# A change to a kernel

A Trainium2 kernel in raw Bass. Each change is traced through the code before it is run; then its result is given, and at the end why.

## The inputs

From the reference program:

~~~python
D_MODEL = 1024
BATCH = 1
SEQ = 256
DEPTH = 1
D_MIX = D_MODEL
GLA_HEADS = 4
GLA_HEAD_V = (D_MIX // 2) // GLA_HEADS
GLA_HEAD_K = GLA_HEAD_V // 2
GLA_GATE_RANK = 16
GLA_GATE_TAU = 16.0
GLA_CHUNK = 64
MOBA_HEADS = 4
MOBA_HEAD_DIM = (D_MIX - GLA_HEADS * GLA_HEAD_V) // MOBA_HEADS
MOBA_BLOCK = 256
MOBA_TOPK = 3
MOBA_QUERY_GROUP = 8
ROPE_THETA = 10000.0
D_FF = -(-8 * D_MODEL // (3 * 256)) * 256
EPS = 1e-6
GLA_QK = GLA_HEADS * GLA_HEAD_K
GLA_V = GLA_HEADS * GLA_HEAD_V
MOBA_W = MOBA_HEADS * MOBA_HEAD_DIM
IN_SIZES = (GLA_QK, GLA_QK, GLA_V, GLA_V, GLA_GATE_RANK, MOBA_W, MOBA_W, MOBA_W)
IN_OFFSETS = tuple(int(o) for o in np.cumsum((0,) + IN_SIZES))
D_IN_PROJ = IN_OFFSETS[-1]
kernel_name = "hymba_gla_moba_hybrid_block"
_drawn_inputs = setup_inputs
def setup_inputs(seed: int = 0) -> dict:
    key = jax.random.key(seed)
    ks = jax.random.split(key, 16)
    f32 = jnp.float32
    nrm = lambda k, shape, fan: jax.random.normal(k, shape, f32) * (fan ** -0.5)
    gain = lambda k, shape: 1.0 + 0.02 * jax.random.normal(k, shape, f32)
    x = jax.random.normal(ks[0], (BATCH, SEQ, D_MODEL), f32)
    offsets = jax.random.randint(ks[1], (BATCH, 1), 0, 1024, dtype=jnp.int32)
    positions = (offsets + jnp.arange(SEQ, dtype=jnp.int32)[None, :]).astype(jnp.int32)
    return {
        "x": x,
        "positions": positions,
        "norm1_gain": gain(ks[2], (DEPTH, D_MODEL)),
        "w_in": nrm(ks[3], (DEPTH, D_MODEL, D_IN_PROJ), D_MODEL),
        "w_gate_up": nrm(ks[4], (DEPTH, GLA_GATE_RANK, GLA_QK), GLA_GATE_RANK),
        "b_gate": 0.1 * jax.random.normal(ks[5], (DEPTH, GLA_QK), f32),
        "gla_out_gain": gain(ks[6], (DEPTH, GLA_HEAD_V)),
        "moba_out_gain": gain(ks[7], (DEPTH, MOBA_HEAD_DIM)),
        "w_out": nrm(ks[8], (DEPTH, D_MIX, D_MODEL), D_MIX),
        "norm2_gain": gain(ks[9], (DEPTH, D_MODEL)),
        "w_ffn_gate": nrm(ks[10], (DEPTH, D_MODEL, D_FF), D_MODEL),
        "w_ffn_up": nrm(ks[11], (DEPTH, D_MODEL, D_FF), D_MODEL),
        "w_ffn_down": nrm(ks[12], (DEPTH, D_FF, D_MODEL), D_FF),
        "final_norm_gain": gain(ks[13], (D_MODEL,)),
    }
def setup_inputs(seed=0):
    import zlib
    import numpy as np
    out = dict(_drawn_inputs(seed))
    spreads = {}
    factors = {'b_gate': 3.565,
     'gla_out_gain': 7.518,
     'moba_out_gain': 4.533,
     'norm2_gain': 4.757,
     'final_norm_gain': 2.75}
    for name, (base, spread) in spreads.items():
        noise = np.random.default_rng([zlib.crc32(name.encode()), seed]).standard_normal(out[name].shape)
        drawn = base * np.exp(spread * noise) if base else spread * noise
        out[name] = __import__('jax').numpy.asarray(drawn.astype(out[name].dtype))
    for name, factor in factors.items():
        out[name] = (out[name] * factor).astype(out[name].dtype)
    return out
~~~

## The kernel

This version passes the check below. Parts that the changes do not touch are left out, as marked.

~~~python
from contextlib import ExitStack
import numpy as np
import concourse.bass as bass
from concourse import mybir
P = 128
SEQ, D = 256, 1024
T = SEQ // P
KC = D // P
HEADS = 4
DV = 128
DK = 64
PAIRS = HEADS // 2
# ... lines 13 to 18 left out
D_FF = 2816
# ... lines 20 to 23 left out
FF = 256
PHASES = D_FF // FF
UNIT = 2048
RAW, RING = 3, 6
# ... lines 28 to 30 left out
UNITS = PHASE0 + 3 * PHASES
LOOPED = (PHASES - 3) // 2
# ... lines 33 to 35 left out
SQUARE = 32
QUADS = P // SQUARE
TURNED, MOVED = (0, 1), (2, 3)
# ... lines 39 to 43 left out
ROOT_D = float(D) ** -0.5
# ... lines 45 to 59 left out
def phase_unit(j):
    return PHASE0 + 3 * j - (1 if j else 0)
def fill(u):
    return u // RAW
def build_block(nc, x, positions, norm1_gain, w_in, w_gate_up, b_gate, gla_out_gain, moba_out_gain,
# ... lines 65 to 69 left out
    with ExitStack() as ctx:
        def sb(name, shape, dt=f32):
            return ctx.enter_context(nc.sbuf_tensor(name, [P, *shape], dt))
        def sem(name):
            return ctx.enter_context(nc.semaphore(name))
        acc = ctx.enter_context(nc.psum_tensor("acc", [P, 4, 512], f32))
        aux = ctx.enter_context(nc.psum_tensor("aux", [P, 4, 512], f32))
# ... lines 77 to 79 left out
        x_sb = sb("x_sb", [T, D])
        aT_hi = sb("aT_hi", [KC, SEQ], f32r)
        aT_lo = sb("aT_lo", [KC, SEQ], f32r)
# ... lines 83 to 92 left out
        minus_half = sb("minus_half", [2 * HEADS])
# ... lines 94 to 101 left out
        ms_f = sb("ms_f", [len(X3_PARTS)])
        ms = sb("ms", [3, T])
        rstd = sb("rstd", [3, T])
# ... lines 105 to 119 left out
        reuse_d = sb("reuse_d", [1024])
# ... lines 121 to 124 left out
        low_w = reuse_d[:, 512:512 + KC * SQUARE].rearrange("p (k w n) -> p k w n", k=KC, n=RANK)
# ... lines 126 to 133 left out
        gain_rows = reuse_d[:, 0:P]
# ... lines 135 to 142 left out
        q_mid, k_mid = (reuse_c[:, 512 * i:512 * i + 512].rearrange("p (t n) -> p t n", t=T) for i in range(2))
        q_cum, k_end = (reuse_c[:, 1024 + QK * i:1024 + QK * (i + 1)] for i in range(2))
        gla_rows = reuse_c[:, 0:GLA_TILES * P].rearrange("p (n c i) -> p c n i", c=QUADS, i=SQUARE)
        gla_squares = reuse_f[:, 0:GLA_TILES * P].rearrange("p (c n i) -> p c n i", c=QUADS, i=SQUARE)
        squares = reuse_c[:, 0:1024]
        silu_g = reuse_c[:, 0:512].rearrange("p (t n) -> p t n", t=T)
        hiddenT = reuse_c[:, 1024:1536]
# ... lines 150 to 155 stand in the diff
        m_flat = reuse_d[:, :].rearrange("p (t n) -> p t n", t=T)
        m_rot = reuse_e[:, :].rearrange("p (w t h d) -> p w t h d", w=2, t=T, h=HEADS)
        s_0 = reuse_e[:, 0:512].rearrange("p (h k) -> p h k", h=HEADS)
        s_1 = reuse_e[:, 512:1536].rearrange("p (h k) -> p h k", h=HEADS)
        m_columns = reuse_a[:, :].rearrange("p (c n i) -> p c n i", c=QUADS, i=SQUARE)
        mT_q = reuse_f[:, 0:1024].rearrange("p (t h s) -> p t h s", t=T, h=HEADS)
        mT_k = reuse_f[:, 1024:2048].rearrange("p (h s) -> p h s", h=HEADS)
        m_rows = reuse_e[:, 0:1024].rearrange("p (n c i) -> p c n i", c=QUADS, i=SQUARE)
        m_squares = reuse_c[:, 0:1024].rearrange("p (c n i) -> p c n i", c=QUADS, i=SQUARE)
# ... lines 165 to 167 left out
        x2_squares = reuse_d[:, :].rearrange("p (t c k i) -> p t c k i", t=T, c=QUADS, i=SQUARE)
# ... lines 169 to 209 left out
        rstd_ready = sem("rstd_ready")
# ... lines 211 to 259 left out
        x2_squares_ready = sem("x2_squares_ready")
        x2T_by_act = sem("x2T_by_act")
        x2T_by_dve = sem("x2T_by_dve")
        x2T_in_psum = sem("x2T_in_psum")
        x2T_hi_ready = sem("x2T_hi_ready")
        x2T_lo_ready = sem("x2T_lo_ready")
        gu_in_psum = sem("gu_in_psum")
# ... lines 267 to 273 stand in the diff
        x3_ready = sem("x3_ready")
        x3_sums_ready = sem("x3_sums_ready")
        gained = sem("gained")
        partial_in_psum = sem("partial_in_psum")
        partial_added = sem("partial_added")
        ms_ready = sem("ms_ready")
        out0_left_ready = sem("out0_left_ready")
# ... lines 281 to 283 left out
        m_moves = nc.dram_tensor("m_moves", (P, QUADS, MOBA_TILES * SQUARE), f32).ap()
        block = ctx.enter_context(nc.Block())
        @block.sync
        def _(sp):
# ... lines 288 to 296 left out
            def load_unit(slot, parts, sems=None):
                for (dst, src), loaded in zip(parts, sems or (raw_loaded[slot],) * 2):
                    sp.dma_start(dst, src).then_inc(loaded, 16)
            def rows_unit(slot, w, row, n_rows, col, width, sems=None):
                buf = raw[:, slot, :].rearrange("p (k n) -> p k n", k=n_rows)
                half = n_rows // 2
                load_unit(slot, [(buf[:, h * half:(h + 1) * half, :],
                                  w[row + h * half * P:row + (h + 1) * half * P, col:col + width]
                                  .rearrange("(k p) n -> p k n", p=P)) for h in range(2)], sems)
            def gate_up_unit(slot, j, h):
                buf = raw[:, slot, :].rearrange("p (k w n) -> p k w n", k=4, w=2)
                rows = slice(4 * P * h, 4 * P * (h + 1))
                load_unit(slot, [(buf[:, :, g, :], w[0, rows, bass.ds(j * FF, FF)].rearrange("(k p) n -> p k n", p=P))
                                 for g, w in enumerate((w_ffn_gate, w_ffn_up))])
            def down_unit(slot, j):
                buf = raw[:, slot, :].rearrange("p (k n) -> p k n", k=2)
                load_unit(slot, [(buf[:, k, :], w_ffn_down[0, bass.ds(j * FF + k * P, P), :]) for k in range(2)])
# ... lines 314 to 327 left out
            def columns_back(moved, moves, columns, landed):
                sp.wait_ge(moved, 16)
                for c in range(QUADS):
                    sp.dma_start(columns[SQUARE * c:SQUARE * (c + 1)].rearrange("p g n i -> p g (n i)"),
                                 moves[:, c, :].rearrange("(g j) n -> j g n", g=QUADS)).then_inc(landed, 16)
            in_units(RAW, RAW + 1)
            sp.wait_ge(up_zeroed, 1)
            for n in range(QUADS):
                sp.dma_start(w_up[n * SQUARE:n * SQUARE + RANK, :], w_gate_up[0]).then_inc(up_loaded, 16)
# ... lines 337 to 344 left out
            for n in range(OUT_UNITS):
                u = IN_UNITS + n
                raw_free(u)
                rows_unit(u % RAW, w_out[0], ((n + 2) % 4) * 2 * P, 2, 0, D)
            def ffn_units(j, u, slot, with_down=True):
                for h in range(2):
                    raw_free(u + h)
                    gate_up_unit((slot + h) % RAW, j, h)
                if with_down:
                    raw_free(u + 2)
                    down_unit((slot + 2) % RAW, j - 1)
            ffn_units(0, PHASE0, PHASE0, with_down=False)
            ffn_units(1, phase_unit(1), phase_unit(1))
            sp.wait_ge(x2_ready, 2 * T)
            sp.dma_start(gain_f, final_norm_gain.unsqueeze(0).to_broadcast([P, D])).then_inc(gain_f_loaded, 16)
            with sp.Fori(0, LOOPED) as i:
                for a in range(2):
                    ffn_units(i * 2 + (2 + a), i * 6 + phase_unit(2 + a), phase_unit(2 + a))
            ffn_units(PHASES - 1, phase_unit(PHASES - 1), phase_unit(PHASES - 1))
            raw_free(UNITS - 1)
            down_unit((UNITS - 1) % RAW, PHASES - 1)
            for ready, n, t, (lo, hi) in ((out0_left_ready, 1, 0, (0, 512)), (out0_right_ready, 1, 0, (512, D)),
                                          (out1_by_dve, 1, 1, OUT1_DVE[0]), (out1_by_dve, 2, 1, OUT1_DVE[1])):
                sp.wait_ge(ready, n)
                sp.dma_start(out[0, t * P:(t + 1) * P, lo:hi], out_sb[:, t, lo:hi]).then_inc(out_stored, 16)
            sp.wait_ge(out_stored, 16 * 5)
        @block.gpsimd
        def _(pool):
            n_seq = [0]
            def then(ins):
                n_seq[0] += 1
                ins.then_inc(pool_seq, 1)
                pool.wait_ge(pool_seq, n_seq[0])
            then(nc.gpsimd.memset(ident[:, :], 0.0))
# ... lines 379 to 390 left out
            then(nc.gpsimd.memset(minus_half[:, :], -0.5))
# ... lines 392 to 397 left out
            then(nc.gpsimd.affine_select(out=diagonal, in_=diagonal, compare_op=ALU.is_ge, fill=MASKED, base=0,
# ... lines 399 to 401 left out
            then(nc.gpsimd.memset(before_mid, -1.0 / TAU))
# ... lines 403 to 405 left out
            def wide_rstd(norm, t):
                pool.wait_ge(ss_ready, norm * T + t + 1)
                then(nc.gpsimd.tensor_scalar(ms[:, norm, t:t + 1], ss[:, norm, t:t + 1], 1.0 / D, EPS, ALU.mult, ALU.add))
                nc.gpsimd.tensor_tensor(rstd[:, norm, t:t + 1], ms[:, norm, t:t + 1], minus_half[:, 0:1],
                                        ALU.pow).then_inc(rstd_ready, 1)
            pool.wait_ge(low_loaded, 16)
            pool.wait_ge(gains_ready, 1)
            nc.gpsimd.tensor_tensor(low_w, low_raw[:, :, :].unsqueeze(2).to_broadcast(LOW_COPIES),
                                    gains[:, NORM1_ROW:NORM1_ROW + KC].unsqueeze(2).unsqueeze(3).to_broadcast(LOW_COPIES),
                                    ALU.mult).then_inc(low_w_ready, 1)
# ... lines 416 to 418 left out
            nc.gpsimd.memset(reuse_b[:, :], 0.0).then_inc(a_zeroed, 1)
            for group in range(2):
                pool.wait_ge(ms_h_ready, group + 1)
                nc.gpsimd.tensor_tensor(rstd_h[:, group, :], ms_h[:, group, :], minus_half[:, :],
                                        ALU.pow).then_inc(rstd_h_ready, 1)
            for t in range(T):
                wide_rstd(1, t)
            for n in range(2):
                pool.wait_ge(x3_sums_ready, n + 1)
                then(nc.gpsimd.tensor_scalar(ms_f[:, n:n + 1], ss_f[:, n:n + 1], ms_f[:, 0:1] if n else EPS, None, ALU.add))
# ... lines 429 to 434 stand in the diff
        def _(pe):
            def product(dst, k, t, right_hi, right_lo, first, last, left_hi=aT_hi, left_lo=aT_lo):
                tok = slice(t * P, (t + 1) * P)
                nc.tensor.matmul(dst, left_hi[:, k, tok], right_hi, start=first, stop=False)
                nc.tensor.matmul(dst, left_hi[:, k, tok], right_lo, start=False, stop=False)
                return nc.tensor.matmul(dst, left_lo[:, k, tok], right_hi, start=False, stop=last)
            def unit_ready(u):
                pe.wait_ge(hi_ready, u - EARLY + 1)
                pe.wait_ge(lo_ready, u - EARLY + 1)
            def weights(slot, width, k, lo=0, hi=None):
                hi = width if hi is None else hi
                return (w_hi[:, slot, k * width + lo:k * width + hi], w_lo[:, slot, k * width + lo:k * width + hi])
# ... lines 447 to 472 left out
            def first_row(k):
                right_hi, right_lo = weights(k // 4, 512, k % 4)
                toks = [slice(t * P, (t + 1) * P) for t in range(T)]
                pe.wait_ge(xT_hi_ready, k + 1)
                pe.wait_ge(first_hi_ready, k) if k else pe.wait_ge(row0_hi_ready, 1)
                for t in range(T):
                    nc.tensor.matmul(acc[:, t, :], aT_hi[:, k, toks[t]], right_hi, start=k == 0, stop=False)
                pe.wait_ge(first_lo_ready, k + 1)
                for t in range(T):
                    nc.tensor.matmul(acc[:, t, :], aT_hi[:, k, toks[t]], right_lo, start=False, stop=False)
                pe.wait_ge(xT_lo_ready, k + 1)
                for t in range(T):
                    last = nc.tensor.matmul(acc[:, t, :], aT_lo[:, k, toks[t]], right_hi, start=False, stop=k == KC - 1)
# ... lines 486 to 489 left out
            def gate_low():
                pe.wait_ge(low_w_ready, 1)
                pe.wait_ge(xT_raw_ready, KC // 2)
                for k in range(KC):
                    group = slice(k % QUADS * SQUARE, (k % QUADS + 1) * SQUARE)
                    last = nc.tensor.matmul(aux[group, 2, 0:SEQ], low_w[:, k, :, :].rearrange("p w n -> p (w n)"),
                                            xT_raw[k // 2][:, k % 2 * SEQ:(k % 2 + 1) * SEQ], start=k < QUADS, stop=k >= QUADS)
# ... lines 497 to 512 left out
            def transposes(bank, blocks):
                for n, src in enumerate(blocks):
                    last = nc.tensor.transpose(aux[:, bank, n * P:(n + 1) * P], src, ident[:, :])
                return last
            def logits():
                pe.wait_ge(lowT_ready, 1)
                pe.wait_ge(up_loaded, 16 * QUADS)
# ... lines 520 to 522 left out
            def cumulate():
# ... lines 524 to 527 left out
                for t, tri in enumerate((tri_rest, tri_cum)):
                    cols, dst = slice(t * QK, (t + 1) * QK), slice((1 - t) * QK, (2 - t) * QK)
# ... lines 530 to 537 left out
            def gla_scores():
                pe.wait_ge(glaT_ready, 1)
                for t in range(T):
                    for pair in range(PAIRS):
                        col = (t * PAIRS + pair) * P
                        for par in range(2):
                            rows = slice(par * DK, (par + 1) * DK)
# ... lines 545 to 576 left out
            def gla_updates():
                pe.wait_ge(block_ready, 10)
                pe.wait_ge(gla_ops_ready, 4)
                for pair in range(PAIRS):
                    for par in range(2):
                        h, rows = 2 * pair + par, slice(par * DK, (par + 1) * DK)
                        cols = slice(h * DV, (h + 1) * DV)
# ... lines 584 to 586 left out
            def gla_outputs():
                pe.wait_ge(a_ready, 2)
                pe.wait_ge(states_ready, 2)
                for t in range(T):
                    for h in range(HEADS):
                        cols = slice(h * DV, (h + 1) * DV)
# ... lines 593 to 604 left out
            def out_product(t, group, n):
                for k in range(4):
                    u = IN_UNITS + 2 * group + k // 2
                    last = product(acc[:, 2 * t + n, :], group * HEADS + k, t,
                                   *weights(u % RING, D, k % 2, 512 * n, 512 * n + 512),
# ... lines 610 to 615 left out
                pe.wait_ge(x2_ready, 2 * t + 2)
                transposes(X2T_BANKS[t], [x_sb[:, t, k * P:(k + 1) * P] for k in range(4, KC)]).then_inc(x2T_in_psum, 1)
            def gate_up(slot, h, t, parity):
                for k in range(4):
                    last = product(aux[:, GATE_UP_BANKS[parity][t], :], 4 * h + k, t, *weights(slot, 512, k),
                                   h == 0 and k == 0, h == 1 and k == 3)
                if t == 1:
# ... lines 623 to 632 stand in the diff
                for k in ks:
                    ins = product(acc[:, 2 * t + n, lo_col - 512 * n:hi_col - 512 * n], k, t,
                                  *weights(slot, D, k, lo_col, hi_col), first and k == 0, (last or stop) and k == 1, *left)
                return ins
            def hiddenT_ready(j):
                pe.wait_ge(hiddenT_hi_ready, j)
                pe.wait_ge(hiddenT_lo_ready, j)
            def down(slot, j, first=False):
                hiddenT_ready(j)
                for t in range(T):
                    for n in range(2):
                        last = down_part(slot, t, 512 * n, 512 * n + 512, first)
                last.then_inc(unit_used, 1)
            def gate_up_phase(u, slot, parity):
                for h in range(2):
                    unit_ready(u + h)
                    for t in range(T):
                        gate_up((slot + h) % RING, h, t, parity)
            def ffn_phase(j, u, slot, parity, first=False):
                gate_up_phase(u, slot, parity)
                unit_ready(u + 2)
                down((slot + 2) % RING, j, first=first)
# ... lines 655 to 688 left out
            ffn_phase(1, phase_unit(1), phase_unit(1), 1, first=True)
            with pe.Fori(0, LOOPED) as i:
                for a in range(2):
                    ffn_phase(i * 2 + (2 + a), i * 6 + phase_unit(2 + a), phase_unit(2 + a), a)
            j, u = PHASES - 1, phase_unit(PHASES - 1)
            gate_up_phase(u, u, j % 2)
            before, final = (u + 2) % RING, (UNITS - 1) % RING
# ... lines 696 to 710 stand in the diff
                    last = product(aux[:, bank, 0:hi - lo], k, t, *weights(final, D, k, lo, hi), k == 0, k == 1, aT_hi, aT_lo)
                last.then_inc(down_in_psum, 1)
        @block.scalar
        def _(act):
            n_seq = [0]
            def then(ins):
                n_seq[0] += 1
                ins.then_inc(act_seq, 1)
                act.wait_ge(act_seq, n_seq[0])
# ... lines 720 to 723 left out
            def split_as(slot, fills, used=None):
                act.wait_ge(raw_loaded[slot % RAW], fills * 32)
                if used is not None:
                    act.wait_ge(unit_used, used)
                nc.scalar.copy(w_hi[:, slot % RING, :], raw[:, slot % RAW, :]).then_inc(hi_ready, 1)
            def split(u):
                split_as(u, fill(u), u - RING + 1 if u >= RING else None)
            def sum_squares(norm, t):
                nc.scalar.activation(reuse_f[:, t * D:(t + 1) * D], x_sb[:, t, :], ACT.Square,
                                     accum_out=ss[:, norm, t:t + 1]).then_inc(ss_ready, 1)
            def take_block(b, dst):
                for t in range(T):
# ... lines 736 to 739 left out
                    act.wait_ge(rstd_ready, t + 1)
                    nc.scalar.activation(dst[:, t], acc[:, 2 * (b % 2) + t, :], ACT.Copy,
                                         scale=rstd[:, 0, t:t + 1]).then_inc(block_ready, 1)
            def take_xT(chunks):
                for k in chunks:
                    act.wait_ge(xT_in_psum, k // 2 + 1)
                    nc.scalar.mul(aT_hi[:, k, :], aux[:, k // 2, (k % 2) * SEQ:(k % 2 + 1) * SEQ],
                                  gains[:, NORM1_ROW + k:NORM1_ROW + k + 1]).then_inc(xT_hi_ready, 1)
            def split_first(n):
                act.wait_ge(first_loaded[n], 16)
                cols = slice((n % 4) * 512, (n % 4 + 1) * 512)
                nc.scalar.copy(w_hi[:, n // 4, cols], raw[:, n // 4, cols]).then_inc(first_hi_ready, 1)
# ... lines 752 to 755 left out
            def copy_xT(pair):
                act.wait_ge(xT_lo_ready, 2 * pair + 2)
                nc.scalar.copy(xT_raw[pair], aux[:, pair, :]).then_inc(xT_raw_ready, 1)
# ... lines 759 to 764 left out
            for h in range(2):
                act.wait_ge(half_loaded[h], 16)
                half = slice(h * UNIT // 2, (h + 1) * UNIT // 2)
                nc.scalar.copy(w_hi[:, EARLY, half], raw[:, EARLY, half]).then_inc((half_hi_ready, hi_ready)[h], 1)
# ... lines 769 to 776 left out
            then(nc.scalar.activation(soft, log_a, ACT.Abs))
            then(nc.scalar.activation(soft, soft, ACT.Exp, scale=-1.0))
# ... lines 779 to 794 left out
            def move_gla(pairs):
                for g, c in pairs:
                    last = nc.scalar.copy(glaT[SQUARE * c:SQUARE * (c + 1), :, SQUARE * g:SQUARE * (g + 1)],
                                          gla_squares[SQUARE * g:SQUARE * (g + 1), c, :, :])
                return last
            moves = [(g, c) for g in range(QUADS) for c in range(QUADS)]
# ... lines 801 to 808 left out
            nc.scalar.copy(mT_k[:, 0:2, :], aux[:, 3, :].rearrange("p (h s) -> p h s", h=2)).then_inc(mT_by_act, 1)
            split(9)
            take_block(3, mv)
            act.wait_ge(m_columns_back, 16 * QUADS)
            nc.scalar.copy(mT_q.rearrange("p t h (g i) -> p (t h) g i", g=QUADS),
# ... lines 814 to 824 left out
            for b in range(2):
                act.wait_ge(probT_in_psum, b + 1)
                nc.scalar.copy(probT[:, b, :, :], aux[:, b, :].rearrange("p (h q) -> p h q", h=HEADS)).then_inc(probT_by_act, 1)
# ... lines 828 to 836 left out
            def take_headsT(group, banks):
# ... lines 838 to 840 left out
                for t, bank in enumerate(banks):
                    act.wait_ge(headsT_in_psum, 2 * group + t + 1)
                    nc.scalar.mul(aT_hi[:, base:base + HEADS, t * P:(t + 1) * P],
                                  aux[:, bank, :].rearrange("p (h q) -> p h q", h=HEADS),
                                  gains[:, row:row + 1]).then_inc(headsT_hi_ready, 1)
            def take_r(t):
                nc.scalar.activation(silu_r[:, t, :, :], acc[:, 2 + t, :].rearrange("p (h v) -> p h v", h=HEADS), ACT.Silu,
                                     scale=rstd[:, 0, t:t + 1]).then_inc(silu_r_ready, 1)
# ... lines 849 to 858 left out
            def move_heads(t, groups):
                act.wait_ge(heads_turned, t + 1)
                for g in groups:
                    for c in range(QUADS):
                        last = nc.scalar.copy(gla_headsT[SQUARE * c:SQUARE * (c + 1), t, :, SQUARE * g:SQUARE * (g + 1)],
                                              head_squares_sb[SQUARE * g:SQUARE * (g + 1), t, c, :, :])
                last.then_inc(heads_by_act, 1)
            def take_gla_headsT(t):
                act.wait_ge(heads_by_act, t + 1)
                nc.scalar.mul(aT_hi[:, HEADS:2 * HEADS, t * P:(t + 1) * P], gla_headsT[:, t, :, :],
# ... lines 869 to 872 left out
            move_heads(1, range(QUADS))
            take_gla_headsT(1)
            def take_x2T(t, k, src):
                nc.scalar.mul(aT_hi[:, k, t * P:(t + 1) * P], src,
# ... lines 877 to 886 left out
            def move_x2_squares(t):
                act.wait_ge(x2_squares_ready, t + 1)
                for g in MOVED:
                    for c in range(QUADS):
                        last = nc.scalar.copy(x2T_left[SQUARE * c:SQUARE * (c + 1), t, :, SQUARE * g:SQUARE * (g + 1)],
                                              x2_squares[SQUARE * g:SQUARE * (g + 1), t, c, :, :])
                last.then_inc(x2T_by_act, 1)
            def take_gate(j, u, parity):
                for t in range(T):
# ... lines 896 to 899 left out
                    if isinstance(j, int):
                        act.wait_ge(rstd_ready, T + t + 1)
                    nc.scalar.activation(silu_g[:, t, :], aux[:, GATE_UP_BANKS[parity][t], 0:FF], ACT.Silu,
                                         scale=rstd[:, 1, t:t + 1]).then_inc(silu_ready, 1)
# ... lines 904 to 915 left out
            def take_hiddenT(dst, src):
                nc.scalar.copy(dst, src.rearrange("p (k s) -> p k s", k=2)).then_inc(hiddenT_hi_ready, 1)
            def ffn_phase(j, u, fills, slot, parity, n_units=3):
                act.wait_ge(hiddenT_built, j)
                act.wait_ge(unit_used, u)
                take_hiddenT(pT_hi[:, :, :], hiddenT)
                for n in range(n_units):
                    split_as(slot + 3 + n, fills, u + (n + 4 - RING))
                take_gate(j, u, parity)
            ffn_phase(1, phase_unit(1), fill(phase_unit(2) + 1), phase_unit(1), 1)
            with act.Fori(0, LOOPED) as i:
                for a in range(2):
                    ffn_phase(i * 2 + (2 + a), i * 6 + phase_unit(2 + a), i * 2 + fill(phase_unit(3 + a) + 1),
                              phase_unit(2 + a), a)
# ... lines 930 to 937 stand in the diff
                nc.scalar.activation(reuse_f[:, t * D + lo:t * D + hi], x_sb[:, t, lo:hi], ACT.Square, scale=ROOT_D,
# ... lines 939 to 947 stand in the diff
            act.wait_ge(ms_ready, 1)
            then(nc.scalar.activation(ms_f[:, 4:5], ss_f[:, 4:5], ACT.Ln, bias=ms_f[:, 3:4]))
            nc.scalar.activation(rstd[:, 2, 1:2], ms_f[:, 4:5], ACT.Exp, scale=-0.5).then_inc(rstd_ready, 1)
            act.wait_ge(rstd_ready, 2 * T + 2)
            act.wait_ge(gained, 6)
            lo, hi = OUT1_ACT
            nc.scalar.mul(out_sb[:, 1, lo:hi], out_sb[:, 1, lo:hi], rstd[:, 2, 1:2]).then_inc(out1_right_ready, 1)
            act.wait_ge(out1_right_ready, 1)
            act.dma_start(out[0, P:SEQ, lo:hi], out_sb[:, 1, lo:hi]).then_inc(out_stored, 16)
        @block.vector
        def _(dve):
            n_seq = [0]
            def then(ins):
                n_seq[0] += 1
                ins.then_inc(dve_seq, 1)
                dve.wait_ge(dve_seq, n_seq[0])
            def split(u, slot=None):
                slot = u if slot is None else slot
                dve.wait_ge(hi_ready, u - EARLY + 1)
                nc.vector.tensor_tensor(w_lo[:, slot % RING, :], raw[:, slot % RAW, :],
                                        w_hi[:, slot % RING, :].bitcast(f32), ALU.subtract).then_inc(lo_ready, 1)
            def lo_of_scaled(out_lo, src, gain, hi):
                return nc.vector.scalar_tensor_tensor(out=out_lo, in0=src, scalar=gain, in1=hi.bitcast(f32),
                                                      op0=ALU.mult, op1=ALU.subtract)
            def take_xT(chunks):
                for k in chunks:
                    dve.wait_ge(xT_hi_ready, k // 2 * 2 + 2)
                    lo_of_scaled(aT_lo[:, k, :], aux[:, k // 2, (k % 2) * SEQ:(k % 2 + 1) * SEQ],
                                 gains[:, NORM1_ROW + k:NORM1_ROW + k + 1], aT_hi[:, k, :]).then_inc(xT_lo_ready, 1)
            def split_first(n):
                slot, cols = n // 4, slice((n % 4) * 512, (n % 4 + 1) * 512)
# ... lines 979 to 984 left out
                nc.vector.tensor_tensor(w_lo[:, slot, cols], raw[:, slot, cols], w_hi[:, slot, cols].bitcast(f32),
                                        ALU.subtract).then_inc(first_lo_ready, 1)
# ... lines 987 to 998 left out
            def nearest_turns():
                then(nc.vector.tensor_scalar(turns, ang, 1.0 / (2.0 * np.pi), MAGIC, ALU.mult, ALU.add))
                then(nc.vector.tensor_scalar(turns, turns, -MAGIC, None, ALU.add))
            def take_off(n, part):
                then(nc.vector.scalar_tensor_tensor(out=ang, in0=n, scalar=-part, in1=ang, op0=ALU.mult, op1=ALU.add))
# ... lines 1004 to 1007 left out
            for t in range(T):
                last = nc.vector.tensor_scalar(ang[:, t * HALF:(t + 1) * HALF], freq[:, :], pos_f[:, t:t + 1], None, ALU.mult)
            then(last)
            nearest_turns()
            for h in range(2):
                dve.wait_ge((half_hi_ready, hi_ready)[h], 1)
                half = slice(h * UNIT // 2, (h + 1) * UNIT // 2)
                last = nc.vector.tensor_tensor(w_lo[:, EARLY, half], raw[:, EARLY, half], w_hi[:, EARLY, half].bitcast(f32),
                                               ALU.subtract)
            last.then_inc(lo_ready, 1)
            then(nc.vector.tensor_copy(turns_hi, turns))
            then(nc.vector.tensor_tensor(turns_lo, turns, turns_hi.bitcast(f32), ALU.subtract))
# ... lines 1020 to 1029 left out
            dve.wait_ge(rstd_ready, T)
            dve.wait_ge(bias_loaded, 16)
            for t in range(T):
                last = nc.vector.scalar_tensor_tensor(out=log_a[:, t, :], in0=aux[:, 1, t * QK:(t + 1) * QK],
                                                      scalar=rstd[:, 0, t:t + 1], in1=gate_bias, op0=ALU.mult, op1=ALU.add)
# ... lines 1035 to 1040 left out
            then(nc.vector.scalar_tensor_tensor(out=log_a, in0=log_a, scalar=0.0, in1=soft, op0=ALU.min, op1=ALU.subtract))
            then(nc.vector.tensor_copy(log_hi, reuse_b[:, 512:1024]))
            nc.vector.tensor_tensor(log_lo, reuse_b[:, 512:1024], log_hi.bitcast(f32), ALU.subtract).then_inc(log_a_ready, 1)
# ... lines 1044 to 1047 left out
            then(nc.vector.tensor_scalar(ang, ang, PI_BELOW, -PI_BELOW, ALU.min, ALU.max))
            nc.vector.scalar_tensor_tensor(out=sin_arg, in0=ang, scalar=-1.0, in1=ang, op0=ALU.mult, op1=ALU.max).then_inc(angles_ready, 1)
            def rotate(which):
# ... lines 1051 to 1056 left out
                nc.vector.tensor_tensor(out, both, cos_t[:, :, :].unsqueeze(2).to_broadcast([P, T, 2 * HEADS, HALF]), ALU.mult)
                nc.vector.tensor_tensor(rot_tmp[0], b, sin, ALU.mult).then_inc(turned, 1)
                nc.vector.tensor_tensor(rot_tmp[1], a, sin, ALU.mult).then_inc(turned, 1)
                dve.wait_ge(turned, 2 * which + 1)
                nc.vector.tensor_tensor(out_a, out_a, rot_tmp[0], ALU.subtract)
# ... lines 1062 to 1065 left out
            nc.vector.scalar_tensor_tensor(out=q_mid, in0=gqk[:, :, 0:QK], scalar=float(DK) ** -0.5, in1=q_mid,
                                           op0=ALU.mult, op1=ALU.mult).then_inc(gla_ops_ready, 1)
            nc.vector.tensor_tensor(k_mid, gqk[:, :, QK:2 * QK], k_mid, ALU.mult).then_inc(gla_ops_ready, 1)
            nc.vector.scalar_tensor_tensor(out=q_cum, in0=gqk[:, 1, 0:QK], scalar=float(DK) ** -0.5, in1=q_cum,
                                           op0=ALU.mult, op1=ALU.mult).then_inc(gla_ops_ready, 1)
            nc.vector.tensor_tensor(k_end, gqk[:, 0, QK:2 * QK], k_end, ALU.mult).then_inc(gla_ops_ready, 1)
# ... lines 1072 to 1097 left out
            then(last)
            then(nc.vector.reduce_max(row_max[:, HEADS:2 * HEADS], s_1, AX.X))
            nc.vector.tensor_scalar(neg_max[:, HEADS:2 * HEADS], row_max[:, HEADS:2 * HEADS], -SCALE, None,
                                    ALU.mult).then_inc(max_ready, 1)
            dve.wait_ge(scores_in_psum, 3)
            then(nc.vector.tensor_tensor(s_0, aux[:, 1, :].rearrange("p (h k) -> p h k", h=HEADS),
                                         causal[:, P:2 * P].unsqueeze(1).to_broadcast([P, HEADS, P]), ALU.add))
            then(nc.vector.reduce_max(row_max[:, 0:HEADS], s_0, AX.X))
            nc.vector.tensor_scalar(neg_max[:, 0:HEADS], row_max[:, 0:HEADS], -SCALE, None, ALU.mult).then_inc(max_ready, 1)
# ... lines 1107 to 1113 left out
            def head_squares(group):
                dve.wait_ge(sq_ready, 2 * group + 2)
                then(nc.vector.reduce_sum(ss_h[:, group, :], squares.rearrange("p (c v) -> p c v", v=DV), AX.X))
            def normed(group, t, bank, dst):
                factor = rstd_h[:, group, t * HEADS:(t + 1) * HEADS].unsqueeze(2).to_broadcast([P, HEADS, DV])
                return nc.vector.tensor_tensor(dst, aux[:, bank, :].rearrange("p (h v) -> p h v", h=HEADS), factor, ALU.mult)
            dve.wait_ge(probs_ready, 2)
            then(nc.vector.scalar_tensor_tensor(out=l2_h[:, :], in0=row_sum[:, :], scalar=EPS, in1=row_sum[:, :],
                                                op0=ALU.mult, op1=ALU.mult))
            head_squares(0)
            nc.vector.scalar_tensor_tensor(out=ms_h[:, 0, :], in0=ss_h[:, 0, :], scalar=1.0 / DV, in1=l2_h[:, :],
                                           op0=ALU.mult, op1=ALU.add).then_inc(ms_h_ready, 1)
            dve.wait_ge(update_in_psum, 1)
            for par in range(2):
                rows = slice(par * DK, (par + 1) * DK)
# ... lines 1129 to 1136 left out
            nc.vector.tensor_scalar(ms_h[:, 1, :], ss_h[:, 1, :], 1.0 / DV, EPS, ALU.mult, ALU.add).then_inc(ms_h_ready, 1)
            def take_headsT(group, banks):
# ... lines 1139 to 1141 left out
                for t, bank in enumerate(banks):
                    dve.wait_ge(headsT_hi_ready, 2 * group + t + 1)
                    dst = slice(base, base + HEADS), slice(t * P, (t + 1) * P)
                    lo_of_scaled(aT_lo[:, dst[0], dst[1]], aux[:, bank, :].rearrange("p (h q) -> p h q", h=HEADS),
                                 gains[:, row:row + 1], aT_hi[:, dst[0], dst[1]]).then_inc(headsT_lo_ready, 1)
# ... lines 1147 to 1151 left out
            then(normed(1, 1, 2, o_gla[:, 1, :, :]))
            for t in range(T):
                nc.vector.tensor_tensor(o_gla[:, t, :, :], o_gla[:, t, :, :], silu_r[:, t, :, :], ALU.mult).then_inc(heads_ready, 1)
            for t in range(T):
                dve.wait_ge(heads_ready, T + t + 1)
                nc.vector.transpose(head_squares_sb[:, t], o_gla[:, t, :, :].rearrange("p h (c i) -> p c h i", c=QUADS)
                                    ).then_inc(heads_turned, 1)
            rows = o_gla[:, 0, :, :].rearrange("p h (c i) -> p h c i", c=QUADS)
            for g in (0, 1):
                for c in range(QUADS):
                    last = nc.vector.transpose(gla_headsT[SQUARE * c:SQUARE * (c + 1), 0, :, SQUARE * g:SQUARE * (g + 1)],
                                               rows[SQUARE * g:SQUARE * (g + 1), :, c, :])
            last.then_inc(heads_by_dve, 1)
            def take_gla_headsT(t):
                dve.wait_ge(headsT_hi_ready, T + t + 1)
                dst = slice(HEADS, 2 * HEADS), slice(t * P, (t + 1) * P)
                lo_of_scaled(aT_lo[:, dst[0], dst[1]], gla_headsT[:, t, :, :], gains[:, GLA_ROW:GLA_ROW + 1],
                             aT_hi[:, dst[0], dst[1]]).then_inc(headsT_lo_ready, 1)
            take_gla_headsT(0)
            split(17)
            def residual(t, n, ready):
                cols = slice(512 * n, 512 * n + 512)
                nc.vector.tensor_tensor(x_sb[:, t, cols], acc[:, 2 * t + n, :], x_sb[:, t, cols], ALU.add).then_inc(ready, 1)
            def take_x2T(t, k, src):
                tok = slice(t * P, (t + 1) * P)
                lo_of_scaled(aT_lo[:, k, tok], src, gains[:, NORM2_ROW + k:NORM2_ROW + k + 1],
                             aT_hi[:, k, tok]).then_inc(x2T_lo_ready, 1)
# ... lines 1179 to 1186 left out
            x2_rows = x_sb[:, :, 0:512].rearrange("p t (k c i) -> p t c k i", k=4, c=QUADS)
# ... lines 1188 to 1190 left out
            def turn_x2_left(t, groups):
                for g in groups:
                    for c in range(QUADS):
                        last = nc.vector.transpose(x2T_left[SQUARE * c:SQUARE * (c + 1), t, :, SQUARE * g:SQUARE * (g + 1)],
                                                   x2_rows[SQUARE * g:SQUARE * (g + 1), t, c, :, :])
# ... lines 1196 to 1200 left out
            turn_x2_left(0, TURNED[:1])
            dve.wait_ge(mixed_in_psum, 2)
            residual(0, 1, x2_ready)
            turn_x2_left(0, TURNED[1:]).then_inc(x2T_by_dve, 1)
# ... lines 1205 to 1207 left out
            square_x2_left(1)
            take_x2T_right(0)
            turn_x2_left(1, TURNED).then_inc(x2T_by_dve, 1)
            dve.wait_ge(unit_used, PHASE0)
            residual(1, 1, x2_ready)
            take_x2T_left(1)
            take_x2T_right(1)
# ... lines 1215 to 1222 stand in the diff
                                                   op0=ALU.mult, op1=ALU.mult).then_inc(hidden_ready, 1)
            def build_hiddenT(j):
                dve.wait_ge(hidden_ready, j * 2)
                rows = hidden.rearrange("p t (k c i) -> p t k c i", k=2, c=QUADS)
                cols = hiddenT.rearrange("p (k t g i) -> p t k g i", k=2, t=T, g=QUADS)
                for g in range(QUADS):
                    for c in range(QUADS):
                        last = nc.vector.transpose(cols[SQUARE * c:SQUARE * (c + 1), :, :, g, :],
                                                   rows[SQUARE * g:SQUARE * (g + 1), :, :, c, :])
                last.then_inc(hiddenT_built, 1)
            def take_hiddenT(j, hi, lo, src):
# ... lines 1234 to 1252 stand in the diff
                if n < 3:
                    residual(t, lo // 512, x3_ready)
                else:
                    dve.wait_ge(partial_added, 1)
                    nc.vector.tensor_tensor(x_sb[:, t, lo:hi], aux[:, LAST_BANKS[n - 3], 0:hi - lo], x_sb[:, t, lo:hi],
                                            ALU.add).then_inc(x3_ready, 1)
            def gain_part(n, half=None):
                t, lo, hi = X3_PARTS[n]
                if half is not None:
                    lo, hi = lo + 256 * half, lo + 256 * half + 256
                dve.wait_ge(x3_ready, n + 1)
                nc.vector.tensor_tensor(out_sb[:, t, lo:hi], x_sb[:, t, lo:hi], gain_f[:, lo:hi], ALU.mult).then_inc(gained, 1)
# ... lines 1265 to 1270 stand in the diff
            x3_part(2)
            x3_part(3)
            gain_part(2, 0)
            x3_part(4)
            gain_part(2, 1)
            dve.wait_ge(x3_sums_ready, 4)
            nc.vector.scalar_tensor_tensor(out=ms_f[:, 3:4], in0=ss_f[:, 2:3], scalar=EPS, in1=ss_f[:, 3:4],
                                           op0=ALU.add, op1=ALU.add).then_inc(ms_ready, 1)
            for n in range(3, 5):
                gain_part(n)
            dve.wait_ge(rstd_ready, 2 * T + 2)
            dve.wait_ge(gained, 5)
            for lo, hi in OUT1_DVE:
                nc.vector.tensor_scalar(out_sb[:, 1, lo:hi], out_sb[:, 1, lo:hi], rstd[:, 2, 1:2], None,
                                        ALU.mult).then_inc(out1_by_dve, 1)
_INS = ["x", "positions", "norm1_gain", "w_in", "w_gate_up", "b_gate", "gla_out_gain", "moba_out_gain", "w_out",
        "norm2_gain", "w_ffn_gate", "w_ffn_up", "w_ffn_down", "final_norm_gain"]
def kernel(**inputs):
    import numpy as _np
    import concourse.bacc as _bacc
    from concourse import mybir as _mybir
    from concourse.bass_utils import run_bass_kernel_spmd as _run
# ... lines 1293 to 1297 left out
    out = nc.dram_tensor("out", (1, SEQ, D), _mybir.dt.float32, kind="ExternalOutput").ap()
# ... lines 1299 to 1301 left out
~~~

## The check

Each version is built for the chip and then run in the instruction-level simulator with its race detector on. The run must end, and the outputs must be finite and agree with the reference within bounds. A version can fail by a data race, a semaphore race, a deadlock, NaN or inf, wrong values, a read of memory that it has not written, or a refusal by the build. The simulator fills memory that was never written with NaN and refuses most reads of bytes that still belong to an earlier tile.

## Change 1, to the kernel above

~~~diff
--- before.py
+++ after.py
@@ -150,6 +150,7 @@
         hidden = reuse_c[:, 512:1024].rearrange("p (t n) -> p t n", t=T)
         out_sb = reuse_e[:, :].rearrange("p (t n) -> p t n", t=T)
         gla_headsT = reuse_b[:, :].rearrange("p (t h s) -> p t h s", t=T, h=HEADS)
+        last_squares = reuse_d[:, 0:FF].rearrange("p (c k i) -> p c k i", c=QUADS, i=SQUARE)
         head_squares_sb = reuse_c[:, 0:1024].rearrange("p (t c h i) -> p t c h i", t=T, c=QUADS, i=SQUARE)
         m_raw = reuse_d[:, :].rearrange("p (t h d) -> p t h d", t=T, h=HEADS)
         o_moba = m_raw
@@ -267,7 +268,8 @@
         silu_ready = sem("silu_ready")
         hidden_ready = sem("hidden_ready")
         hiddenT_built = sem("hiddenT_built")
-        hiddenT_in_psum = sem("hiddenT_in_psum")
+        last_squares_ready = sem("last_squares_ready")
+        last_moved = sem("last_moved")
         hiddenT_hi_ready = sem("hiddenT_hi_ready")
         hiddenT_lo_ready = sem("hiddenT_lo_ready")
         down_in_psum = sem("down_in_psum")
@@ -429,6 +431,8 @@
             nc.gpsimd.tensor_tensor(rstd[:, 2, 0:1], ms_f[:, 1:2], minus_half[:, 0:1], ALU.pow).then_inc(rstd_ready, 1)
             pool.wait_ge(rstd_ready, 2 * T + 1)
             pool.wait_ge(gained, 2)
+            nc.gpsimd.tensor_scalar(out_sb[:, 0, 0:512], out_sb[:, 0, 0:512], rstd[:, 2, 0:1], None,
+                                    ALU.mult).then_inc(out0_left_ready, 1)
             nc.gpsimd.tensor_scalar(out_sb[:, 0, 512:D], out_sb[:, 0, 512:D], rstd[:, 2, 0:1], None,
                                     ALU.mult).then_inc(out0_right_ready, 1)
         @block.tensor
@@ -623,10 +627,6 @@
                     last.then_inc(unit_used, 1)
                 elif h == 1:
                     last.then_inc(gu_in_psum, 1)
-            def last_hidden_transposed():
-                pe.wait_ge(hidden_ready, PHASES * 2)
-                transposes(1, [hidden[:, t, k * P:(k + 1) * P] for k in range(2)
-                               for t in range(T)]).then_inc(hiddenT_in_psum, 1)
             def down_part(slot, t, lo_col, hi_col, first=False, last=False, ks=(0, 1), stop=False):
                 left = (aT_hi, aT_lo) if last else (pT_hi, pT_lo)
                 n = lo_col // 512
@@ -696,15 +696,14 @@
             unit_ready(u + 2)
             hiddenT_ready(j)
             down_part(before, 0, 0, 512)
-            down_part(before, 0, 512, D, ks=(0,))
-            last_hidden_transposed()
-            down_part(before, 0, 512, D, ks=(1,))
+            down_part(before, 0, 512, D)
             down_part(before, 1, 0, 512)
             unit_ready(UNITS - 1)
             hiddenT_ready(PHASES)
             for t, lo, hi in X3_PARTS[:2]:
                 down_part(final, t, lo, hi, last=True).then_inc(down_in_psum, 1)
             down_part(before, 1, 512, D, stop=True).then_inc(partial_in_psum, 1)
+            hiddenT_ready(PHASES + 1)
             down_part(final, *X3_PARTS[2], last=True).then_inc(down_in_psum, 1)
             for bank, (t, lo, hi) in zip(LAST_BANKS, X3_PARTS[3:]):
                 for k in range(2):
@@ -930,8 +929,20 @@
             ffn_phase(PHASES - 1, phase_unit(PHASES - 1), fill(phase_unit(PHASES) + 1), phase_unit(PHASES - 1),
                       (PHASES - 1) % 2, n_units=1)
             nc.scalar.preload_act_table_set("natural_log_exp_and_others")
-            act.wait_ge(hiddenT_in_psum, 1)
-            take_hiddenT(aT_hi[:, 0:2, :], aux[:, 1, :])
+            hiddenT_blocks = hiddenT.rearrange("p (k t g i) -> p t k g i", k=2, t=T, g=QUADS)
+            def take_last_hiddenT(t):
+                act.wait_ge(hiddenT_built, PHASES + t)
+                nc.scalar.copy(aT_hi[:, 0:2, t * P:(t + 1) * P], hiddenT.rearrange("p (k s) -> p k s", k=2)[:, :, t * P:(t + 1) * P]
+                               ).then_inc(hiddenT_hi_ready, 1)
+            take_last_hiddenT(0)
+            act.wait_ge(last_squares_ready, 1)
+            for g in MOVED:
+                for c in range(QUADS):
+                    last = nc.scalar.copy(hiddenT_blocks[SQUARE * c:SQUARE * (c + 1), 1, :, g, :],
+                                          last_squares[SQUARE * g:SQUARE * (g + 1), c, :, :])
+            last.then_inc(last_moved, 1)
+            act.wait_ge(last_moved, 1)
+            take_last_hiddenT(1)
             def x3_squares(n):
                 t, lo, hi = X3_PARTS[n]
                 act.wait_ge(x3_ready, n + 1)
@@ -939,9 +950,6 @@
                                      accum_out=ss_f[:, n:n + 1]).then_inc(x3_sums_ready, 1)
             for n in range(2):
                 x3_squares(n)
-            act.wait_ge(rstd_ready, 2 * T + 1)
-            act.wait_ge(gained, 1)
-            nc.scalar.mul(out_sb[:, 0, 0:512], out_sb[:, 0, 0:512], rstd[:, 2, 0:1]).then_inc(out0_left_ready, 1)
             for n in range(2, 5):
                 x3_squares(n)
             act.wait_ge(x3_sums_ready, 5)
@@ -1215,8 +1223,8 @@
             split(18)
             split(19)
             split(20)
-            def take_up(j, parity):
-                for t in range(T):
+            def take_up(j, parity, tiles=range(T)):
+                for t in tiles:
                     dve.wait_ge(silu_ready, j * 2 + (t + 1))
                     nc.vector.scalar_tensor_tensor(out=hidden[:, t, :], in0=aux[:, GATE_UP_BANKS[parity][t], FF:2 * FF],
                                                    scalar=rstd[:, 1, t:t + 1], in1=silu_g[:, t, :],
@@ -1234,19 +1242,38 @@
                 dve.wait_ge(hiddenT_hi_ready, j)
                 nc.vector.tensor_tensor(lo, src.rearrange("p (k s) -> p k s", k=2), hi.bitcast(f32),
                                         ALU.subtract).then_inc(hiddenT_lo_ready, 1)
-            def ffn_phase(j, u, slot, parity, n_units=3):
+            def ffn_phase(j, u, slot, parity, n_units=3, tiles=range(T)):
                 build_hiddenT(j)
                 take_hiddenT(j, pT_hi[:, :, :], pT_lo[:, :, :], hiddenT)
                 for n in range(n_units):
                     split(u + 3 + n, slot + 3 + n)
-                take_up(j, parity)
+                take_up(j, parity, tiles)
             take_up(0, 0)
             ffn_phase(1, phase_unit(1), phase_unit(1), 1)
             with dve.Fori(0, LOOPED) as i:
                 for a in range(2):
                     ffn_phase(i * 2 + (2 + a), i * 6 + phase_unit(2 + a), phase_unit(2 + a), a)
-            ffn_phase(PHASES - 1, phase_unit(PHASES - 1), phase_unit(PHASES - 1), (PHASES - 1) % 2, n_units=1)
-            take_hiddenT(PHASES, aT_hi[:, 0:2, :], aT_lo[:, 0:2, :], aux[:, 1, :])
+            ffn_phase(PHASES - 1, phase_unit(PHASES - 1), phase_unit(PHASES - 1), (PHASES - 1) % 2, n_units=1, tiles=(0,))
+            hidden_blocks = hidden.rearrange("p t (k c i) -> p t c k i", k=2, c=QUADS)
+            hiddenT_blocks = hiddenT.rearrange("p (k t g i) -> p t k g i", k=2, t=T, g=QUADS)
+            def turn_last_hidden(t, groups):
+                for g in groups:
+                    for c in range(QUADS):
+                        last = nc.vector.transpose(hiddenT_blocks[SQUARE * c:SQUARE * (c + 1), t, :, g, :],
+                                                   hidden_blocks[SQUARE * g:SQUARE * (g + 1), t, c, :, :])
+                last.then_inc(hiddenT_built, 1)
+            def take_last_hiddenT(t):
+                tok = slice(t * P, (t + 1) * P)
+                dve.wait_ge(hiddenT_hi_ready, PHASES + t)
+                nc.vector.tensor_tensor(aT_lo[:, 0:2, tok], hiddenT.rearrange("p (k s) -> p k s", k=2)[:, :, tok],
+                                        aT_hi[:, 0:2, tok].bitcast(f32), ALU.subtract).then_inc(hiddenT_lo_ready, 1)
+            dve.wait_ge(hidden_ready, PHASES * 2 - 1)
+            turn_last_hidden(0, range(QUADS))
+            take_up(PHASES - 1, (PHASES - 1) % 2, (1,))
+            dve.wait_ge(hidden_ready, PHASES * 2)
+            nc.vector.transpose(last_squares, hidden_blocks[:, 1]).then_inc(last_squares_ready, 1)
+            take_last_hiddenT(0)
+            turn_last_hidden(1, TURNED)
             def x3_part(n):
                 t, lo, hi = X3_PARTS[n]
                 dve.wait_ge(down_in_psum, n + 1)
@@ -1265,6 +1292,8 @@
             dve.wait_ge(gain_f_loaded, 16)
             for n in range(2):
                 x3_part(n)
+                if n == 0:
+                    take_last_hiddenT(1)
                 gain_part(n)
             dve.wait_ge(partial_in_psum, 1)
             residual(1, 1, partial_added)
~~~

### Trace

1. The diff, hunk by hunk:
 - `last_squares`: new view of `reuse_d[:, 0:256]`, shape [P, 4, 2, 32].
 - Semaphore `hiddenT_in_psum` goes; `last_squares_ready` and `last_moved` come.
 - Pool: new `tensor_scalar` on `out_sb[:, 0, 0:512]`, increments `out0_left_ready`.
 - PE: `last_hidden_transposed` (aux bank 1) goes; `down_part(before, 0, 512, D)` is whole again; new `hiddenT_ready(PHASES + 1)` before part 2.
 - ACT: last hiddenT taken per token tile; 8 copies from `last_squares`; the `out_sb[:, 0, 0:512]` multiply goes with its waits on `rstd_ready` 2*T+1 and `gained` 1.
 - DVE: `take_up` and `ffn_phase` take `tiles`; the last phase turns hidden with 32x32 transposes; `take_last_hiddenT(1)` sits between `x3_part(0)` and `gain_part(0)`.

2. `last_squares` indices. `transpose(last_squares, hidden_blocks[:, 1])` turns each 32x32 block in its own partition group: partition 32g+i', entry (c, k, j), holds hidden of token 32g+j, tile 1, feature 128k+32c+i'. The ACT copy for g in (2, 3) moves it to partition 32c+i', entry (t=1, k, g, j). That is the feature-by-token layout of `hiddenT`. The DVE does g in (0, 1) directly with [32, 2, 32] operands on both sides. All 16 (g, c) pairs of tile 1 are covered once, and tile 0 covers `range(QUADS)`.

3. Who else owns `reuse_d[:, 0:256]`? Among printed views, the last is `x2_squares`, read by ACT in `move_x2_squares`. ACT runs its FFN phases after that, and the DVE waits on `hiddenT_hi_ready` from those phases, so the bytes are free. Whether `gain_f` is an alias lies in left-out lines; its load follows only `x2_ready` 4, which does not cover ACT's reads of `x2_squares`, so sharing `reuse_d` would already race there.

4. Counts with PHASES = 11. `hiddenT_built` is 10 after the phases j = 1..10; `turn_last_hidden(0)` makes 11 and `turn_last_hidden(1, TURNED)` 12. ACT waits 11 and 12. `hiddenT_hi_ready` is 10, then 11, 12; the DVE waits 11, 12. `hiddenT_lo_ready` follows, and PE waits 11 before parts 0 and 1, 12 before part 2. `hidden_ready` is 20 after j = 9, 21 after tile 0, 22 after tile 1, matching the waits `PHASES * 2 - 1` and `PHASES * 2`. All agree.

5. Does ACT overwrite `aT_hi[:, 0:2]` while PE reads it in the last gate/up? ACT's own `take_gate` for both tiles precedes the new copies, and the removed PSUM wait is replaced by `hiddenT_built` 11, behind `silu_ready` and `hidden_ready` 21. Tile 0's `aT` tokens are read by `gate_up(h=0, t=0)`, which PE issued before the `gu_in_psum` increment at h = 1, t = 0; matmuls complete in program order. The waits in `take_gate` for t = 1 are left out, but `hidden` tile 1 needs the finished aux accumulation, so tile 1 is ordered as well. `aT_lo` is written only after the ACT copy.

6. Does `turn_last_hidden(0)` overwrite `hiddenT` while phase 10 still reads it? ACT's read is behind `hiddenT_hi_ready` 10, which the DVE waited for in `take_hiddenT(10)`. The DVE's own read precedes `take_up` tile 0, whose increment is awaited. For tile 1, the transposes touch other columns than ACT's tile 0 copy, and ACT's MOVED copies touch other token groups than the DVE's TURNED ones. ACT waits `last_moved` before rereading its own copies. Closed.

7. Deadlock check: DVE runs turn 0, up 1, squares, lo 0, turn 1, `x3_part(0)`, lo 1. Part 0 needs lo count 11, already produced. PE reaches the wait for 12 after part 0 has been issued, and ACT needs only counts the DVE made before `x3_part(0)`. No cycle. The last aux banks are written by PE after lo 12, hence after the DVE's aux read of tile 1.

8. Pool's new multiply reads `rstd[:, 2, 0:1]` and `out_sb[:, 0, 0:512]`. It stands behind `gained` 2, so both DVE products of tile 0 are done. SBUF operands only, legal for that engine. SP stores after `out0_left_ready` 1. The remaining support is `pool.wait_ge(rstd_ready, 2 * T + 1)`, i.e. 5.

9. Which increments can meet that 5? Two rows of norm 0 and two of norm 1 make 4. Pool's own `pow` on `rstd[:, 2, 0:1]` adds one; ACT's `Exp` on `rstd[:, 2, 1:2]` adds another. Before the change, ACT executed `act.wait_ge(rstd_ready, 2 * T + 1)` ahead of `x3_squares(2)`, so its increment could come only after Pool's: fifth was Pool, sixth was ACT. That wait left with the removed multiply.

10. Does another path still order Pool's increment before ACT's? ACT's `Exp` stands behind `x3_sums_ready` 5 (ACT's own increments), `ms_ready` 1 and its own `act_seq`. `ms_ready` is incremented by the DVE after `x3_sums_ready` 4, computing from `ss_f[:, 2:3]` and `ss_f[:, 3:4]`. The DVE's steps up to there wait on `down_in_psum`, `partial_in_psum`, `partial_added`, `x3_ready`, `gain_f_loaded` and hiddenT counts: PE, ACT, DVE and SP, with no count from Pool's norm 2 work. PE's tail waits on none either. ACT's `gained` 6 and `rstd_ready` 6 come after the `Exp`. No edge is left.

11. Consequence: if Pool is late after `x3_sums_ready` 2, ACT may supply the fifth increment. Pool's wait is then met while its own `pow` may not have landed, and both Pool multiplies could read `rstd[:, 2, 0:1]` too early. The Trainium skill states that engines are independent processors synchronized only through semaphores, so a usual time gap is not an order. Waits for 6 on ACT and DVE need both increments and stay sound.

12. Weighing. The turned layout, the counts and the buffer reuse all close. The one fault is in `rstd_ready`: a wait for 5 that either of two unordered increments from different engines can meet. Pool would normally be far ahead, so values would probably come out right and no hang follows, but a detector judging by ordering should report the semaphore. The consequent early read of `rstd` is the same fault seen second. The forecast is a semaphore race.

Verdict before the run: it fails with a semaphore race (chance of passing: 9 in 100).

### Result

The version failed with a semaphore race.

~~~text
SemaphoreRace: Activation (I-1793) increments semaphore 151:rstd_ready from 5 to 6 and is not ordered after Pool (I-308)'s wait for it >= 5, which can be met by Pool (I-306) (incremented it to 5) and also by this update: on hardware the wait may pass after either.
~~~

## Trying a fix

Steps 9 to 11 found it. Pool's `pow` (I-306) makes `rstd_ready` 5, Pool's `2 * T + 1` wait is I-308, and ACT's unordered `Exp` increment is I-1793. The repair tried here puts that increment behind Pool's; a wait for 5 directly before the `Exp` does so and leaves the moved multiply on Pool.

~~~diff
--- before.py
+++ after.py
@@ -956,4 +956,5 @@
             act.wait_ge(ms_ready, 1)
             then(nc.scalar.activation(ms_f[:, 4:5], ss_f[:, 4:5], ACT.Ln, bias=ms_f[:, 3:4]))
+            act.wait_ge(rstd_ready, 2 * T + 1)
             nc.scalar.activation(rstd[:, 2, 1:2], ms_f[:, 4:5], ACT.Exp, scale=-0.5).then_inc(rstd_ready, 1)
             act.wait_ge(rstd_ready, 2 * T + 2)
~~~

With ACT's increment behind the wait, only Pool's `pow` can supply the fifth count. The sixth then follows an increment that Pool's wait counted, which is safe. No cycle arises: Pool needs only `x3_sums_ready` 2, which ACT has produced by then. Counts and buffers stay unchanged. The remaining risk is a second fault in the new hiddenT path, or in an alias on left-out lines, that the first report hid; the printed orders there appear closed. Chance of passing: 91 in 100.

The patched version passed the check.

The run confirms that the wait before the `Exp` removes the race and that the new hiddenT path hid no second fault the check can see; the patched version was not run on a chip. It cures the fault: the fifth increment is Pool's alone. The `Exp` can no longer run ahead of Pool's `pow`; ACT's multiply after it already waited for both increments through `2 * T + 2`. The printed lines show no other place to mend.

## Why change 1 failed

The rule is that of a wait for at least a count: an increment that the wait did not count is safe when ordered after the wait, or after the increments that the wait counted. Before the change, ACT's wait ahead of `x3_squares(2)` gave the second of these orders.

For a chip, the Trainium skill says engines synchronize only through semaphores, so the wait in the failing version could pass early. Whether Pool's multiplies would then read stale bytes is unclear: writer and readers are Pool instructions in program order over the same start partition, and the skill's stale-read warning concerns different cores.

The trace in hindsight. The forecast was right. Steps 9 and 10 decided it: the lost ACT wait, then the search for another edge.

Step 3 is false in "its load follows only `x2_ready` 4": SP also passes the `raw_free` calls inside `ffn_units(0, ...)` and `ffn_units(1, ...)`, whose waits are left out. So "would already race there" rested on unseen lines. The patched version keeps the new `reuse_d` view, and the check found nothing there.

Step 11's early read of `rstd` was an unproven consequence; the result reports the semaphore alone and leaves that doubt open. The run of the patched version found no fault in the layout, counts and reuse of steps 2 and 4 to 7.

To carry over. When work moves to another engine and its waits are deleted, check whether a deleted wait also ordered that engine's later increment of a shared semaphore. Where two engines increment it, each increment that a wait does not count, but that could meet the wait in place of a counted one, must be ordered after that wait, or after the increments that the wait counts.
